# A change to a kernel

A Trainium2 kernel in raw Bass. Each change is traced through the code before it is run; then its result is given, and at the end why.

## The inputs

From the reference program:

~~~python
D_MODEL = 1024
BATCH = 1
SEQ = 512
DEPTH = 1
N_HEADS = 8
N_KV_GROUPS = 2
GROUP_SIZE = N_HEADS // N_KV_GROUPS
HEAD_DIM = 64
NSA_WIDTH = N_HEADS * HEAD_DIM
KV_WIDTH = N_KV_GROUPS * HEAD_DIM
CMP_STRIDE = 16
CMP_BLOCK = 2 * CMP_STRIDE
CMP_HIDDEN = 256
SEL_BLOCK = 64
SEL_PER_CMP = SEL_BLOCK // CMP_STRIDE
N_SELECT = 16
WINDOW = 512
Q_BLOCK = 128
LRU_WIDTH = 512
LRU_BLOCKS = 8
LRU_BLOCK_DIM = LRU_WIDTH // LRU_BLOCKS
CONV_WIDTH = 4
LRU_C = 8.0
N_BUCKETS = 32
MAX_DISTANCE = 128
N_BRANCHES = 2
EPS = 1e-6
NEG = -1e30
FORCE_SCORE = 1e9
IN_SIZES = (NSA_WIDTH, 6 * KV_WIDTH, NSA_WIDTH, 3 * N_HEADS, LRU_WIDTH, LRU_WIDTH, N_BRANCHES * D_MODEL)
D_IN = NSA_WIDTH + 6 * KV_WIDTH + NSA_WIDTH + 3 * N_HEADS + LRU_WIDTH + LRU_WIDTH + N_BRANCHES * D_MODEL
M_HEADS = 4
M_HEAD_DIM = 128
M_WIDTH = M_HEADS * M_HEAD_DIM
CHUNK = 64
D_HEADS = 4
D_HEAD_DIM = 64
D_V_DIM = 2 * D_HEAD_DIM
D_WIDTH = D_HEADS * D_V_DIM
ROPE_THETA = 500000.0
ROPE_DIM = D_HEAD_DIM // 4
def setup_inputs(seed=0):
    out = dict(first_inputs(seed))
    for name, value in second_inputs(seed + 1).items():
        if name != "x":
            out[name + "_2"] = value
    return out
def setup_inputs(seed=0):
    import zlib
    import numpy as np
    out = dict(_drawn_inputs(seed))
    spreads = {}
    factors = {'q_norm_gain': 7.312,
     'k_norm_gain': 5.484,
     'cmp_b1': 7.085,
     'lru_ba': 8.0,
     'lru_bx': 8.0,
     'norm1_w_2': 6.824,
     'b_igate_2': 64.0,
     'conv_b_2': 57.942,
     'mlstm_norm_w_2': 5.03,
     'q_norm_w_2': 8.0,
     'k_norm_w_2': 8.0,
     'lam_q1_2': 64.0,
     'lam_k1_2': 64.0,
     'lam_q2_2': 8.0,
     'lam_k2_2': 8.0,
     'subln_w_2': 4.897,
     'norm2_w_2': 2.866,
     'b_rg_2': 6.79,
     'b_re_2': 5.318}
    for name, (base, spread) in spreads.items():
        noise = np.random.default_rng([zlib.crc32(name.encode()), seed]).standard_normal(out[name].shape)
        drawn = base * np.exp(spread * noise) if base else spread * noise
        out[name] = __import__('jax').numpy.asarray(drawn.astype(out[name].dtype))
    for name, factor in factors.items():
        out[name] = (out[name] * factor).astype(out[name].dtype)
    return out
~~~

## The kernel

This version passes the check below. Parts that the changes do not touch are left out, as marked.

~~~python
import numpy as np
import concourse.bass as bass
from concourse import mybir
F32 = mybir.dt.float32
I32 = mybir.dt.int32
U32 = mybir.dt.uint32
ALU = mybir.AluOpType
ACT = mybir.ActivationFunctionType
AX = mybir.AxisListType
S, D = 512, 1024
NT = 4
NEG = -1e30
EPS = 1e-6
NX = 32
NP = NX // 2
# ... lines 16 to 64 left out
    def __init__(self, sem, step=1):
        self.sem, self.step, self.n, self.values = sem, step, 0, {}
    def up(self, *name):
        self.n += self.step
        self.values[name] = self.n
        return self.sem, self.step
    def at(self, *name):
        return self.sem, self.values.get(name, 0)
# ... lines 73 to 75 left out
        self.free, self.filled = (free, n), (full, 1)
        self.full, self.read, self.out = (full, n + 1), (free, 1), (free, n + 1)
# ... lines 78 to 84 left out
    def take(self, lo, hi, *name):
        i = self.turn.get((lo, hi), lo)
        self.turn[lo, hi] = lo + (i + 1 - lo) % (hi - lo)
        u = self.uses[name] = Use(self.aps[i], self.fulls[i], self.frees[i], self.n[i])
        self.n[i] += 1
        return u
    def use(self, *name):
        return self.uses.get(name) or Use(self.aps[0], self.fulls[0], self.frees[0], 0)
# ... lines 93 to 95 left out
    def wait_ge(self, sem, value):
        if self.seen.get(str(sem), 0) < value:
            self.e.wait_ge(sem, value)
            self.seen[str(sem)] = value
# ... lines 100 to 102 left out
    def take(self, *a, **k):
        return self
# ... lines 105 to 114 left out
def build(nc, A, out, CD, COFF, CSMALL):
    counts = []
    def sig(*names, step=1):
        made = [Count(nc.alloc_semaphore(n), step) for n in names]
        counts.extend(made)
        return made if len(made) > 1 else made[0]
# ... lines 121 to 123 left out
    X = sbuf("X", NT * D)
    HT = sbuf("HT", 8 * S)
    COLA, COLB = sbuf("COLA", 96), sbuf("COLB", 128)
    GBC = sbuf("GBC", 2048)
    SM = sbuf("SM", 2720)
    WIQ = sbuf("W0", 4160)
    W = [WIQ[:, 0:4096]] + [sbuf(f"W{i}", 4096) for i in range(1, 4)]
    AR = 22552
    AN = sbuf("AN", AR)
    B = Banks([nc.alloc_psum_tensor(f"PS{i}", [128, 512], F32).ap() for i in range(8)],
              [nc.alloc_semaphore(f"bank{i}_full") for i in range(8)],
              [nc.alloc_semaphore(f"bank{i}_free") for i in range(8)])
# ... lines 136 to 144 left out
    xs = X.rearrange("p (i d) -> p i d", i=NT)
    hT = HT.rearrange("p (c t) -> p c t", c=8)
    ident, ones = k("ident"), k("ones")
    eps, one = k("eps"), k("one")
    def tile(i):
        return slice(i * 128, (i + 1) * 128)
    def wv(slot, kc, nw):
        return W[slot][:, 0:kc * nw].rearrange("p (c n) -> p c n", c=kc)
    def wsrc(w, n0, nw):
        return w.rearrange("(c p) n -> p c n", p=128)[:, :, n0:n0 + nw]
# ... lines 155 to 190 left out
    DEN, DM, DRS, SUB = small(4), small(64), small(16), small(1)
# ... lines 192 to 204 left out
    GL = area(2048).rearrange("p (c t) -> p c t", c=4)
    PBo = o
    PB = [area(512) for _ in range(4)]
    TY = area(512)
    RG = area(2048).rearrange("p (c t) -> p c t", c=4)
    GN = area(2048).rearrange("p (c t) -> p c t", c=4)
# ... lines 211 to 217 left out
    B2 = area(2048).rearrange("p (h k) -> p h k", h=8)
    BC = area(4 * 248).rearrange("p (i h c) -> p i h c", i=4, h=8)
    MISC = AN[:, 21984:22552]
    MT1 = AN[:, KVo:KVo + 4096].rearrange("p (c t) -> p c t", c=8)
    IG1 = GBC.rearrange("p (c t) -> p c t", c=4)
# ... lines 223 to 225 left out
    glf = GL.rearrange("p c t -> p (c t)")
# ... lines 227 to 229 left out
    flip, flips = MISC[:, 0:128], MISC[:, 128:256]
    ROWA, ROWB = AN[:, 6144:6272], AN[:, 6272:6400]
    BCT = AN[:, QRo:QRo + 1024].rearrange("p (g t) -> p g t", g=2)
    xn1 = AN[:, KVo:KVo + 4096].rearrange("p (i d) -> p i d", i=NT)
    rgf = RG.rearrange("p c t -> p (c t)")
    RAWU = [rgf[:, 516 * n:516 * n + 516] for n in range(2)]
    B1R, HIDT = TY[0:1, 0:512], TY[:, 0:256]
    PCT = [PB[3], TY]
    YT = QT
# ... lines 239 to 248 stand in the diff
    KM = area(2048).rearrange("p (c t) -> p c t", c=4)
    VA = area(4 * 516).rearrange("p (i h d) -> p i h d", i=4, h=4)
    OM = area(2048).rearrange("p (i d) -> p i d", i=4)
    QDR = area(2048).rearrange("p (i d) -> p i d", i=4)
    KDR = area(2048).rearrange("p (i d) -> p i d", i=4)
# ... lines 254 to 278 left out
    half_t = [hT[:, 4 * a:4 * a + 4, 256 * b:256 * b + 256] for a in range(2) for b in range(2)]
    TS = [X[:, 1024 * n:1024 * n + 1024].rearrange("p (c t) -> p c t", c=4) for n in range(4)]
    WH = [[W[s][:, 1024 * x:1024 * x + 1024].rearrange("p (c f) -> p c f", c=4) for x in range(3)] for s in range(2)]
# ... lines 282 to 284 left out
    P1C, U2, U3, U4 = ([SQ2[:, 1024 * n + 256 * x:1024 * n + 256 * x + 256] for n in range(2)] for x in range(4))
# ... lines 286 to 312 left out
    NE = len(WE)
# ... lines 314 to 331 left out
    consts_in, gain_in, line_in, rows_in, w2c_in, small_in, bd_in, bars_in, wr_in, more_in = sig(
# ... lines 333 to 337 left out
    ring = sig(*[f"ring{i}_in" for i in range(4)], step=16)
# ... lines 339 to 350 left out
    lru_act, lru_dve, gate_act = sig("lru_act", "lru_dve", "gate_act")
    sel_act, sel_dve = sig("sel_act", "sel_dve")
# ... lines 353 to 358 stand in the diff
    qk_dve, qk_act, set_dve = sig("qk_dve", "qk_act", "set_dve")
    set_act = sig("set_act")
# ... lines 361 to 365 left out
    def sp_x(sp, ws):
        for i in range(NT):
            sp.dma_start(xs[:, i, :], A["x"][0, tile(i), :]).then_inc(*x_in[i].up())
        sp.dma_start(MISC[:, 0:256], CD[:, CSMALL + 2048:CSMALL + 2304]).then_inc(*more_in.up())
# ... lines 370 to 377 left out
        for name, src, cnt in (
                ("conv_w", A["conv_w"].rearrange("j (r c) -> (j r) c", c=128), 16),
                ("conv_b", r128(A["conv_b"]), 4), ("lru_ba", r128(A["lru_ba"]), 4),
                ("lru_bx", r128(A["lru_bx"]), 4), ("lam", r128(A["lru_lambda"]), 4),
                ("b1", A["cmp_b1"].rearrange("k (r c) -> (k r) c", c=128), 4),
                ("pe", A["cmp_pe"].rearrange("k (j u) d -> (k j) (u d)", u=2), 32)):
            pool.dma_start(ROWA[n:n + cnt, :], src).then_inc(*rows_in.up())
            n += cnt
        for src, cnt in ((A["q_norm_gain"].rearrange("(a d) -> a d", a=1), 1), (A["k_norm_gain"], 3)):
# ... lines 387 to 391 left out
        for src, cnt in (
                (A["norm1_w_2"].rearrange("a (r c) -> (a r) c", c=128), 8),
                (A["norm2_w_2"].rearrange("a (r c) -> (a r) c", c=128), 8),
                (A["conv_w_2"].rearrange("a j (r c) -> (a j r) c", c=128), 32),
                (A["conv_b_2"].rearrange("a (r c) -> (a r) c", c=128), 8),
                (A["subln_w_2"], 1), (A["mlstm_norm_w_2"][0], 4),
# ... lines 398 to 536 left out
    def pe_tokens(pe, wp, name, slot, nw, tiles=range(NT)):
# ... lines 538 to 801 left out
        def step(n, ins):
            ins.then_inc(*spl_dve.up(n))
            wd.wait_ge(*spl_dve.at(n))
# ... lines 805 to 839 left out
        turn("lam", dve.tensor_scalar(LV[0:1, 3:4], LV[0:1, 2:3], -LAM0, None, ALU.add))
    PAIRS = [(i, br, r) for i in range(NT) for br in range(2) for r in range(4)]
    UNITS = [(i, br, 4 * g + r) for i, br, r in PAIRS for g in range(2)]
    NU = len(UNITS)
    STEPS = NU + 6
    EARLY = 8
    ATT_PARTS = 16
# ... lines 847 to 873 left out
    def pe_compressed(pe, wp, i, x):
        ph = x - 4
# ... lines 876 to 893 left out
    def pe_values(pe, wp, p):
# ... lines 895 to 906 left out
        for j in range(i + 1):
            for g in range(2):
                gr = slice(64 * g, 64 * g + 64)
# ... lines 910 to 913 left out
    def pe_ada(pe, wp, p):
        kind, quarter = divmod(PARTS[p], 4)
        a = ada_sum(p)
        u = B.take(0, 8, "ada", p) if p < EARLY else B.take(6, 7, "ada", p) if p < ATT_PARTS else B.take(6, 8, "ada", p)
# ... lines 918 to 928 stand in the diff
            t.then_inc(*u.filled)
    PARTS = [nb for kind in (0, 1, 3, 4, 2, 5) for nb in range(4 * kind, 4 * kind + 4)]
    def pe_attention(pe, wp):
        for step in range(STEPS):
            p, r = ada_at(step)
            if r == 2 and EARLY < p <= ATT_PARTS:
                pe_ada(pe, wp, p - 1)
# ... lines 936 to 953 left out
            if 0 <= step - 4 < NU:
# ... lines 955 to 959 left out
                    t = pe.transpose(u.ap[:, tile(j)], PU[(step - 4) % 5][:, tile(j)], ident)
# ... lines 961 to 969 stand in the diff
    av_pe, sc_dve, sc_pool = sig("values_pe", "scale_dve", "scale_pool")
    def wait_pt(w, u):
        if u >= 0:
            p = u // 2
            w.wait_ge(*(B.use("acc", PAIRS[p][0]).full if p % 8 == 7 else av_pe.at(p)))
    def act_lru(act, wa, step):
        if step < 4:
# ... lines 977 to 979 left out
            wa.wait_ge(*ada_dve.at(EARLY - 2, 7))
            act.activation(GL[:, m, :], RG[:, m, :], ACT.Tanh, scale=SPN[:, m:m + 1]).then_inc(*lru_act.up("tanh", m))
            wa.wait_ge(*lru_act.at("tanh", m))
            act.activation(RG[:, m, :], RG[:, m, :], ACT.Exp, scale=SPL[:, m:m + 1]).then_inc(*lru_act.up("a", m))
        if step == 12:
            wa.wait_ge(*lru_dve.at("t", 3))
            act.activation(glf, glf, ACT.Sqrt, scale=2.0).then_inc(*lru_act.up("root"))
        if step == 33:
            wa.wait_ge(*B.use("gl", 3).out)
            act.activation(glf, glf, ACT.Silu).then_inc(*lru_act.up("gl"))
# ... lines 990 to 1038 left out
    def dve_compressed(dve, wd, i, x):
        ph = x - 4
# ... lines 1041 to 1066 left out
    def act_compressed(act, wa, i, x):
        ph = x - 4
# ... lines 1069 to 1079 left out
        for step in range(STEPS):
# ... lines 1081 to 1106 left out
        for step in range(NU + 2):
# ... lines 1108 to 1125 left out
    def dve_ada(dve, wd, p, lo, hi):
        a = ada_sum(p)
        s = ada_stage(p)
        wt = EADA[p % 2] if p < EARLY else STAGE[s].rearrange("p (c n) -> p c n", c=8)
        for c in range(lo, hi):
            if p < EARLY:
                wd.wait_ge(*early_ada_in[p % 2].at(p))
            elif c % 4 == 0:
                wd.wait_ge(*(part_in[c // 4].at(p) if p < ATT_PARTS else stage_in[s].at(p)))
            if c == 0:
                if p < 4:
                    wd.wait_ge(*B.use("xT", 3, 1).full)
                elif p < EARLY:
                    wd.wait_ge(*B.use("ada", p - 4).full)
                elif p < EARLY + 2:
                    wd.wait_ge(*av_pe.at(12))
                elif p == ATT_PARTS:
                    wd.wait_ge(*B.use("acc", 3).full)
                else:
                    wd.wait_ge(*B.use("ada", p - 2 if p < ATT_PARTS else p - 3).full)
                dve.tensor_scalar(a, wt[:, 0, :], ca["c2"][:, 0:1], None, ALU.mult).then_inc(*ada_dve.up(p, 0))
            else:
# ... lines 1148 to 1162 stand in the diff
            kx = {0: 0, 1: 1, 3: 2, 4: 3}[kind]
            wd.wait_ge(*u.full)
            dve.tensor_tensor(MODC[:, kx, 2 * quarter:2 * quarter + 2], u.ap[:, 0:2], cb["bada"][:, 2 * PARTS[p]:2 * PARTS[p] + 2],
                              ALU.add).then_inc(*u.read)
    def dve_attention(dve, wd):
        for step in range(STEPS):
            p, r = ada_at(step)
            if r == 3 and EARLY < p <= ATT_PARTS:
# ... lines 1171 to 1182 left out
            if step < NU:
                i, br, h = UNITS[step]
                n = (i + 1) * 128
                lo = max(0, n - 256)
# ... lines 1187 to 1203 left out
    def dve_scale(dve, wd, p):
# ... lines 1205 to 1212 left out
        dve.tensor_tensor(rs, rs, fv(SG[:, i, c:c + 1], [[4, 2]]), ALU.mult).then_inc(*sc_dve.up(p, "gate"))
# ... lines 1214 to 1219 left out
    def sp_merge1(sp, ws):
        wada = A["w_ada_2"][0].rearrange("(c p) n -> p c n", p=128)
        ws.wait_ge(*lru_dve.at("t", 3))
        for g in range(2):
            sp.dma_start(wv(0, 4, 1024)[64 * g:64 * g + 64],
                         A["w_proj_a"][256 * g:256 * g + 256, :].rearrange("(r d) n -> d r n", d=64)).then_inc(*ring[0].up("pa"))
        ws.wait_ge(*B.use("gl", 3).full)
        sp.dma_start(wv(1, 4, 1024), wsrc(A["w_proj_b"], 0, 1024)).then_inc(*ring[1].up("pb"))
        for half in range(2):
            ws.wait_ge(*B.use(("ga0", "ga1")[half], 3).full)
# ... lines 1230 to 1274 stand in the diff
            wp.wait_ge(*lru_dve.at("y", 3))
# ... lines 1276 to 1282 stand in the diff
            wp.wait_ge(*B.use("acc", 3).out)
# ... lines 1284 to 1347 stand in the diff
            wp.wait_ge(*u.free)
            wp.wait_ge(*on_dve.at(name, "xn", i))
            for c4 in range(4):
                t = pe.transpose(u.ap[:, tile(c4)], xn[:, i, tile(4 * q + c4)], ident)
            t.then_inc(*u.filled)
    def act_out(act, wa, name, xn, i, summed):
        wa.wait_ge(*summed)
        act.activation(xn[:, i, :], xs[:, i, :], ACT.Square, accum_out=SS[:, i:i + 1]).then_inc(*on_act.up(name, "sum", i))
        wa.wait_ge(*on_act.at(name, "sum", i))
        act.activation(RS[:, i:i + 1], SS[:, i:i + 1], ACT.Sqrt, bias=eps, scale=1.0 / D).then_inc(*on_act.up(name, "root", i))
    def act_turn_x(act, wa, name, kx, i):
        u = B.use(name, i, 1)
        wa.wait_ge(*mod_dve.at("scale", 3))
        wa.wait_ge(*u.full)
        for c4 in range(4):
            c = 4 + c4
            t = act.activation(hT[:, c, tile(i)], u.ap[:, tile(c4)], ACT.Identity,
                               scale=MODC[:, kx + 1, c:c + 1], bias=MODC[:, kx, c:c + 1])
        t.then_inc(*u.read)
    def dve_norm_x(dve, wd, name, xn, i):
        wd.wait_ge(*on_act.at(name, "root", i))
        dve.reciprocal(RS[:, i:i + 1], RS[:, i:i + 1]).then_inc(*on_dve.up(name, "rs", i))
        wd.wait_ge(*on_dve.at(name, "rs", i))
        dve.tensor_scalar(xn[:, i, :], xs[:, i, :], RS[:, i:i + 1], None, ALU.mult).then_inc(*on_dve.up(name, "xn", i))
    def dve_turn_x(dve, wd, name, kx, i):
        u = B.use(name, i, 0)
        wd.wait_ge(*mod_dve.at("scale", 3))
        wd.wait_ge(*u.full)
        for c4 in range(4):
# ... lines 1377 to 1421 stand in the diff
        sp.dma_start(wv(1, 8, 512), wsrc(w2in, 1024, 512)).then_inc(*ring[1].up("va"))
        ws.wait_ge(*B.use("cm0", 4).full)
        sp.dma_start(wv(3, 8, 512), wsrc(w2in, 1536, 512)).then_inc(*ring[3].up("om"))
# ... lines 1425 to 1432 stand in the diff
    slot_of = {name: (slot, ws_) for name, slot, ws_, _ in HALVES}
    def half_w(slot):
        w = wv(slot, 8, 512)
        return [w[:, 4 * b:4 * b + 4, 256 * a:256 * a + 256] for a in range(2) for b in range(2)]
    def half_dst(name):
        if name == "kd":
# ... lines 1439 to 1449 left out
    def pool_block2(pool, wg):
        def step(n, ins):
            ins.then_inc(*win2_pool.up(*n))
            wg.wait_ge(*win2_pool.at(*n))
        b11, b12, b21, b22 = half_t
        wait_hT2(wg, 3)
        for i, (a, b) in enumerate(((b12, b11), (b22, TS[0]), (b22, b12), (b21, TS[1]))):
            wg.wait_ge(*x_spilled[i].at())
            wg.wait_ge(*on_act.at("xT2", "sum", i))
            wg.wait_ge(*on_dve.at("xT2", "xn", i))
            step(("T", i + 1), pool.tensor_tensor(TS[i], a, b, ALU.subtract))
        earlier = None
        for name, slot, place, _ in HALVES:
            a11, a12, a21, a22 = half_w(slot)
# ... lines 1464 to 1470 stand in the diff
                wg.wait_ge(*B.use(earlier, 6).full)
                wg.wait_ge(*B.use(earlier, 5).full)
            step((name, 1), pool.tensor_tensor(s1, a21, a22, ALU.add))
            step((name, 2), pool.tensor_tensor(s2, s1, a11, ALU.subtract))
            if name in ("cm1", "va"):
                wg.wait_ge(*B.use(earlier, 3).full)
            step((name, 4), pool.tensor_tensor(s4, a12, s2, ALU.subtract))
            step((name, 3), pool.tensor_tensor(a21, a11, a21, ALU.subtract))
            earlier = name
    def pe_half(pe, wp, name, x):
        _, slot, place, tokens = [h for h in HALVES if h[0] == name][0]
        a11, a12, a21, a22 = half_w(slot)
        b11, b12, b21, b22 = half_t
        s1, s2, s4 = WH[place]
# ... lines 1485 to 1488 left out
        wp.wait_ge(*ring[slot].at(name))
        wait_hT2(wp, 3)
        if x in (6, 5, 7, 4):
            wp.wait_ge(*win2_pool.at("T", {5: 1, 6: 2, 7: 3, 4: 4}[x]))
        if x in (6, 5, 3, 7):
            wp.wait_ge(*win2_pool.at(name, {6: 2, 5: 1, 3: 4, 7: 3}[x]))
        for half in range(2):
# ... lines 1496 to 1506 left out
    def dve_half(dve, wd, name, x):
        c11, c12, c21, c22 = half_dst(name)
# ... lines 1509 to 1521 left out
            dve.tensor_tensor(c12, v, c21, ALU.add).then_inc(*win2_dve.up(name, "U4"))
# ... lines 1523 to 1534 left out
    def pe_tokens2(pe, wp, name, slot, i, lo=0, hi=8):
        u = B.take(lo, hi, name, i)
        wp.wait_ge(*u.free)
        wp.wait_ge(*ring[slot].at(name))
# ... lines 1539 to 1542 left out
    def pe_qd(pe, wp, i):
        u = [B.take(0, 8, "qd", i, n) for n in range(2)]
        wp.wait_ge(*u[0].free)
        wp.wait_ge(*u[1].free)
        wp.wait_ge(*ring[0].at("qd"))
        wait_hT2(wp, i)
        w = WIQ.rearrange("p (c n) -> p c n", c=8)
        for c in range(8):
            for n in range(2):
                t = pe.matmul(u[n].ap[:, 0:260], hT[:, c, tile(i)], w[:, c, 260 * n:260 * n + 260], start=c == 0, stop=c == 7)
                if c == 7:
                    t.then_inc(*u[n].filled)
    def act_qd(act, wa, i):
        u = B.use("qd", i, 0)
        wa.wait_ge(*u.full)
        act.activation(IFT[:, i, :], u.ap[:, 0:8], ACT.Copy)
        act.activation(QDR[:, i, 0:252], u.ap[:, 8:260], ACT.Copy).then_inc(*u.read)
        u = B.use("qd", i, 1)
# ... lines 1561 to 1567 stand in the diff
        for n, name in enumerate(("i", "f")):
            u = B.take(0, 8, name)
# ... lines 1570 to 1587 left out
        for n, src in enumerate((QDR, KDR)):
            for h in range(4):
# ... lines 1590 to 1592 left out
                for i in range(NT):
                    t = pe.transpose(u.ap[:, tile(i)], src[:, i, tile(h)], ident)
# ... lines 1595 to 1597 left out
        wa.wait_ge(*qk_dve.at(mm_, 3))
        act.activation(v, v, ACT.Silu).then_inc(*qk_act.up(mm_))
# ... lines 1600 to 1606 stand in the diff
        u = B.use("i")
        wa.wait_ge(*u.full)
        wa.wait_ge(*small_in.at())
        act.activation(IG, u.ap[0:4, :], ACT.Identity, bias=BIF[0:4, 0:1]).then_inc(*u.read)
        wa.wait_ge(*mt_dve.at("m", 7))
# ... lines 1612 to 1655 left out
    def dve_rotate(dve, wd, n):
        src = (QDR, KDR)[n]
        sv = src.rearrange("p i (h d) -> p (i h) d", d=64)
        s4 = src.rearrange("p i (h d) -> p i h d", d=64)
# ... lines 1660 to 1823 left out
    def pe_om(pe, wp, step):
        i, quarter = divmod(step, 4)
# ... lines 1826 to 1876 left out
        for step in range(ND + 3):
# ... lines 1878 to 1907 left out
        for step in range(ND + 3):
# ... lines 1909 to 1937 left out
    def dve_difference(dve, wd, u):
# ... lines 1939 to 1941 left out
        s0, s1 = DM[:, c8 + 2:c8 + 3], DM[:, c8 + 6:c8 + 7]
# ... lines 1943 to 1946 left out
        dve.scalar_tensor_tensor(out=s1, in0=s1, scalar=NLAM, in1=s0, op0=ALU.mult, op1=ALU.mult).then_inc(*diff_dve.up("s1", u))
# ... lines 1948 to 1951 left out
        for step in range(ND + 3):
# ... lines 1953 to 2020 left out
        def step(n, ins):
            ins.then_inc(*win_pool.up(*n))
            wg.wait_ge(*win_pool.at(*n))
# ... lines 2024 to 2044 left out
        a11, a12, a21, a22 = gate_w(g, n)
        b11, b12, b21, b22 = half_t
        s1, s2, s4 = gate_sums(g, n)
# ... lines 2048 to 2085 left out
        dve.tensor_tensor(U4[n], u.ap[:, 0:256], U2[n], ALU.add).then_inc(*win_dve.up(g, n, "U4"))
# ... lines 2087 to 2257 left out
                pool.tensor_tensor(PRE[i], PRE[i - 1], O1[:, i - 1, :], ALU.add).then_inc(*pre_pool.up(i, "half"))
# ... lines 2259 to 2353 left out
        xv = xs[:, i, n * 512:(n + 1) * 512]
# ... lines 2355 to 2373 left out
        dve.tensor_scalar(BS[:, i:i + 1], SS2[:, 2 * i:2 * i + 1], 1.0 / D, EPS, ALU.mult, ALU.add).then_inc(*on_dve.up("half", i))
# ... lines 2375 to 2456 left out
        then("s1", dve.tensor_reduce(G2, LX, AX.X, ALU.add))
# ... lines 2458 to 2499 left out
    def wait_place(w, m, half=1):
        if m >= 3 * NP + NE:
            t, kind = divmod(m - NE - 3 * NP, 2)
            w.wait_ge(*(B.use("dn", NP + t, 1).full if kind else B.use("gu", NP + t).full))
        elif m >= NE:
            e, kind = divmod(m - NE, 3)
# ... lines 2506 to 2522 left out
    def sp_expert(sp, ws, m, halves=(0, 1)):
        e, kind = divmod(m, 3)
        for n in halves:
            wait_place(ws, m, n)
            if kind < 2:
                src = (wg_, wu_)[n][expert_of(e, kind)].rearrange("(p c) f -> p (c f)", c=8)
            else:
                src = wd_[expert_of(e, n)].rearrange("(p c) d -> p (c d)", c=2)
# ... lines 2531 to 2813 left out
        ws = Waits(sp)
# ... lines 2815 to 2827 left out
    def pool_program(pool):
        wg = Waits(pool)
        pool_loads(pool, wg)
# ... lines 2831 to 2837 stand in the diff
        pool_before(pool, wg)
        pool_tiles(pool, wg, 0, NP)
# ... lines 2840 to 2850 left out
        wp = Waits(pe)
# ... lines 2852 to 2891 left out
        wa = Waits(act)
# ... lines 2893 to 2924 left out
        wd = Waits(dve)
# ... lines 2926 to 2981 left out
    A = {}
    for name in NAMES:
        shape, dt = shapes[name]
        A[name] = nc.dram_tensor(f"in_{name}", shape, dt, kind="ExternalInput").ap()
# ... lines 2986 to 3001 left out
~~~

## The check

Each version is built for the chip and then run in the instruction-level simulator with its race detector on. The run must end, and the outputs must be finite and agree with the reference within bounds. A version can fail by a data race, a semaphore race, a deadlock, NaN or inf, wrong values, a read of memory that it has not written, or a refusal by the build. The simulator fills memory that was never written with NaN and refuses most reads of bytes that still belong to an earlier tile. The race detector takes semaphore waits and drains, with what follows from them, as order. Queue order serves between TensorE's matmuls and transposes, except in the row-tile case below; on another engine it does not order a compute instruction's write after an earlier compute instruction's read, whatever the distance. It also counts as data races, when nothing orders them, two engines on one PSUM bank and 32-partition quadrant, reads included; two matmuls from different row tiles of one tiling mode into one bank and quadrant; and two Pool instructions in which different Q7 cores both read or both write the same 16 partitions, the cores being counted from each operand's start partition. A wait on an engine's compute instruction covers its earlier compute instructions. Most reads of SBUF or PSUM bytes last written under another tensor's name are refused, padding included.

## Change 1, to the kernel above

~~~diff
--- before.py
+++ after.py
@@ -239,10 +239,16 @@
     qrf = QR.rearrange("p i d -> p (i d)")
     PU = [PB[0], PB[1], PB[2], qrf[:, 1024:1536], qrf[:, 1536:2048]]
     PT = PT + [qrf[:, 0:512], qrf[:, 512:1024]]
-    ACC = [MISC[:, 0:256], MISC[:, 256:512]]
+    ACC = [MISC[:, 56:312], MISC[:, 312:568]]
     BAR = AN[:, PBo + 1024:PBo + 2048]
     STAGE = [glf, SQ, QR.rearrange("p i d -> p (i d)"), B2.rearrange("p h k -> p (h k)")]
     w1in, w2in = A["w_in"], A["w_in_2"][0]
+    quarters = [MT1[:, 4 * a:4 * a + 4, 256 * b:256 * b + 256] for a in range(2) for b in range(2)]
+    GS = [B2.rearrange("p h k -> p (h k)").rearrange("p (c n) -> p c n", c=4), GL, GN]
+    OS = [W[1][:, 2048 * x:2048 * x + 2048].rearrange("p (c n) -> p c n", c=4) for x in range(2)] + [GN]
+    OT = [a.rearrange("p (c t) -> p c t", c=4) for a in
+          (AN[:, 20992:22016], HT[:, 0:1024], HT[:, 1024:2048], HT[:, 2048:3072])]
+    OU = [rgf[:, 1024 * n:1024 * n + 1024].rearrange("p (j d) -> p j d", j=2) for n in range(2)]
     xn2 = AN[:, 0:4096].rearrange("p (i d) -> p i d", i=NT)
     o = 0
     QM = area(2048).rearrange("p (c t) -> p c t", c=4)
@@ -353,6 +359,9 @@
     max_dve = sig("max_dve")
     ada_dve, mod_dve = sig("ada_dve", "mod_dve")
     sg_act, mt_dve = sig("sigmoid_act", "mt_dve")
+    bars_dve, gate7_pool, gate7_dve, out7_pool, out7_dve = sig(
+        "bars_dve", "gate7_pool", "gate7_dve", "out7_pool", "out7_dve")
+    x_again = sig(*[f"x{i}_again" for i in range(NT)], step=16)
     res_dve, on_act, on_dve = sig("res_dve", "on_act", "on_dve")
     if_act, if_dve = sig("if_act", "if_dve")
     rot_act, rot_dve = sig("rot_act", "rot_dve")
@@ -918,11 +927,8 @@
         wp.wait_ge(*u.free)
         wp.wait_ge(*ada_dve.at(p, 7))
         if kind in (2, 5):
-            p0 = 32 * (kind // 3)
-            wp.wait_ge(*bars_in.at())
-            pe.matmul(u.ap[:, 0:256], ones, a, start=True, stop=False)
-            pe.matmul(u.ap[:, 0:256], ones[p0:p0 + 1, :], BAR[p0:p0 + 1, 256 * quarter:256 * quarter + 256],
-                      start=False, stop=True).then_inc(*u.filled)
+            wp.wait_ge(*bars_dve.at(p))
+            pe.matmul(u.ap[:, 0:256], ones, a, start=True, stop=True).then_inc(*u.filled)
         else:
             for j in range(2):
                 t = pe.matmul(u.ap[:, j:j + 1], a[:, tile(j)], ones[:, 0:1], start=True, stop=True)
@@ -961,9 +967,9 @@
                 t.then_inc(*u.filled)
             if step >= 7 and step % 2:
                 pe_values(pe, wp, (step - 7) // 2)
-            if step > NU:
-                pe_merge1_part(pe, wp, (0, 1, 2, 4, 5)[step - NU - 1])
-        u = B.take(0, 8, "lam")
+            if NU < step <= NU + 4:
+                pe_gate7(pe, wp, *((1, 0), (1, 1), (2, 0), (2, 1))[step - NU - 1])
+        u = B.take(6, 7, "lam")
         wp.wait_ge(*u.free)
         wp.wait_ge(*rope_dve.at("lam"))
         pe.matmul(u.ap[:, 0:1], ones[0:1, :], LV[0:1, 3:4], start=True, stop=True).then_inc(*u.filled)
@@ -1148,15 +1154,20 @@
                 wd.wait_ge(*ada_dve.at(p, c - 1))
                 dve.scalar_tensor_tensor(out=a, in0=wt[:, c, :], scalar=ca["c2"][:, c:c + 1], in1=a,
                                          op0=ALU.mult, op1=ALU.add).then_inc(*ada_dve.up(p, c))
+        kind, quarter = divmod(PARTS[p], 4)
+        if hi == 8 and kind in (2, 5):
+            r = slice(32 * (kind // 3), 32 * (kind // 3) + 1)
+            wd.wait_ge(*bars_in.at())
+            wd.wait_ge(*ada_dve.at(p, 7))
+            dve.tensor_tensor(a[r, :], a[r, :], BAR[r, 256 * quarter:256 * quarter + 256], ALU.add).then_inc(*bars_dve.up(p))
     def ada_stage(p):
-        return 0 if p < ATT_PARTS else (p - ATT_PARTS) % 4
+        return 0 if p < ATT_PARTS else 2 + p % 2
     def dve_mod(dve, wd, p):
         kind, quarter = divmod(PARTS[p], 4)
         u = B.use("ada", p)
         if kind in (2, 5):
             o0 = (kind // 3) * 1024 + quarter * 256
-            for m in range(2 + 2 * (kind // 3)):
-                wd.wait_ge(*sg_act.at("pre", m))
+            wd.wait_ge(*sg_act.at("ga", 0))
             wd.wait_ge(*u.full)
             dve.tensor_copy(GBC[:, o0:o0 + 256], u.ap[:, 0:256]).then_inc(*u.read)
         else:
@@ -1230,45 +1241,79 @@
             sp.dma_start(wv(2 + half, 8, 512), wsrc(w1in, 3864 + 512 * half, 512)).then_inc(*ring[2 + half].up("gb", half))
         for p in range(ATT_PARTS, 24):
             s = ada_stage(p)
-            if p < ATT_PARTS + 4:
-                if s == 0:
-                    ws.wait_ge(*ada_dve.at(p - 1, 7))
-                if s == 1:
-                    ws.wait_ge(*B.use("acc", 3).out)
-                if s == 2:
-                    ws.wait_ge(*B.use("acc", 3).full)
-                if s == 3:
-                    ws.wait_ge(*max_dve.at("max", NU - 1))
+            if p == ATT_PARTS:
+                ws.wait_ge(*B.use("acc", 3).full)
+            elif p == ATT_PARTS + 1:
+                ws.wait_ge(*gate7_pool.at("S", 3))
+                ws.wait_ge(*B.use("g7", 2, 1).full)
+                sp.dma_start(wv(2, 8, 512), wsrc(A["w_out"], 0, 512)).then_inc(*ring[2].up("wo", 0))
+                ws.wait_ge(*B.use("g7", 5, 1).full)
             else:
-                ws.wait_ge(*ada_dve.at(p - 4, 7))
+                ws.wait_ge(*ada_dve.at(p - 2, 7))
             sp.dma_start(STAGE[s].rearrange("p (c n) -> p c n", c=8),
                          wada[:, :, 256 * PARTS[p]:256 * PARTS[p] + 256]).then_inc(*stage_in[s].up(p))
-        for n in range(2):
-            ws.wait_ge(*B.use("gb", 4 * n + 3).full)
-            sp.dma_start(wv(2 + n, 8, 512), wsrc(A["w_out"], 512 * n, 512)).then_inc(*ring[2 + n].up("wo", n))
-    def ada_step(p, half):
-        return 1 + (2 * (p - ATT_PARTS) + half) * 25 // (2 * (24 - ATT_PARTS))
+            if p == ATT_PARTS + 1:
+                ws.wait_ge(*B.use("g7", 4, 1).full)
+                sp.dma_start(wv(3, 8, 512), wsrc(A["w_out"], 512, 512)).then_inc(*ring[3].up("wo", 1))
+                for i in range(NT):
+                    sp.dma_start(xs[:, i, :], A["x"][0, tile(i), :]).then_inc(*x_again[i].up())
+    def pool_gate7(pool, wg):
+        def step(n, ins):
+            ins.then_inc(*gate7_pool.up(*n))
+            wg.wait_ge(*gate7_pool.at(*n))
+        wg.wait_ge(*B.use("xT", 3, 0).out)
+        wg.wait_ge(*B.use("xT", 3, 1).out)
+        b11, b12, b21, b22 = half_t
+        for i, (a, b) in enumerate(((b12, b11), (b22, TS[0]), (b22, b12), (b21, TS[1]))):
+            step(("T", i + 1), pool.tensor_tensor(TS[i], a, b, ALU.subtract))
+    def pool_gate7_weights(pool, wg):
+        def step(n, ins):
+            ins.then_inc(*gate7_pool.up(*n))
+            wg.wait_ge(*gate7_pool.at(*n))
+        (a11, a12), (a21, a22) = half_rows(2), half_rows(3)
+        s1, s2, s4 = GS
+        wg.wait_ge(*ring[2].at("gb", 0))
+        wg.wait_ge(*ring[3].at("gb", 1))
+        wg.wait_ge(*max_dve.at("max", NU - 1))
+        step(("S", 1), pool.tensor_tensor(s1, a21, a22, ALU.add))
+        wg.wait_ge(*ada_dve.at(ATT_PARTS - 1, 7))
+        step(("S", 2), pool.tensor_tensor(s2, s1, a11, ALU.subtract))
+        step(("S", 3), pool.tensor_tensor(a21, a11, a21, ALU.subtract))
+        wg.wait_ge(*B.use("acc", 3).out)
+        step(("S", 4), pool.tensor_tensor(s4, a12, s2, ALU.subtract))
+    def half_rows(slot):
+        w = wv(slot, 8, 512)
+        return w[:, 0:4, :], w[:, 4:8, :]
+    def pe_gate7(pe, wp, x, pair):
+        (a11, a12), (a21, a22) = half_rows(2), half_rows(3)
+        b11, b12, b21, b22 = half_t
+        s1, s2, s4 = GS
+        s, t, lo, hi = {1: (a11, b11, 0, 2), 2: (a12, b21, 2 + 5 * pair, 3 + 5 * pair), 6: (s2, TS[1], 3, 5), 5: (s1, TS[0], 0, 6),
+                        7: (a21, TS[2], 0, 6), 4: (a22, TS[3], 0, 6), 3: (s4, b22, 0, 6)}[x]
+        u = B.take(lo, hi, "g7", x, pair)
+        wp.wait_ge(*u.free)
+        wp.wait_ge(*ring[2].at("gb", 0))
+        wp.wait_ge(*ring[3].at("gb", 1))
+        if x in (6, 5, 7, 4):
+            wp.wait_ge(*gate7_pool.at("T", {5: 1, 6: 2, 7: 3, 4: 4}[x]))
+        if x in (6, 5, 3, 7):
+            wp.wait_ge(*gate7_pool.at("S", {6: 2, 5: 1, 3: 4, 7: 3}[x]))
+        for h in range(2):
+            for c in range(4):
+                m = pe.matmul(u.ap[:, 256 * h:256 * h + 256], s[:, c, tile(2 * pair + h)], t[:, c, :], start=c == 0, stop=c == 3)
+        m.then_inc(*u.filled)
+    def pair_of(u):
+        return u.ap.rearrange("p (m t) -> p m t", m=2)
+    ORDER_B = (4, 5, 6, 7, 0, 1, 2, 3)
+    CHAIN_B, CHAIN_A = {0: 18, 2: 19, 4: 20, 6: 21}, {0: 22, 2: 23}
+    ADA_B, ADA_A = {0: 16, 1: 17, 2: 18, 4: 19, 6: 20}, {0: 21, 2: 22, 4: 23}
     def pe_merge1(pe, wp):
-        for step in range(3, 32):
-            if step not in (4, 5):
-                pe_merge1_part(pe, wp, step)
-            if step == 3:
+        for x in (6, 5, 7, 4, 3):
+            for pair in range(2):
+                pe_gate7(pe, wp, x, pair)
+            if x == 6:
                 pe_ada(pe, wp, ATT_PARTS - 1)
-            for p in range(ATT_PARTS, 24):
-                if step == ada_step(p, 1) + 3:
-                    pe_ada(pe, wp, p)
-    def pe_merge1_part(pe, wp, step):
-        m, ph = divmod(step, 4)
-        half, mh = divmod(m, 4)
-        if ph < 2:
-            u = B.take(0, 6, "gb", m) if ph == 0 else B.use("gb", m)
-            wp.wait_ge(*u.free)
-            wp.wait_ge(*ring[2 + half].at("gb", half))
-            for c in range(4 * ph, 4 * ph + 4):
-                t = pe.matmul(u.ap, wv(2 + half, 8, 512)[:, c, tile(mh)], hT[:, c, :], start=c == 0, stop=c == 7)
-            if ph == 1:
-                t.then_inc(*u.filled)
-        elif ph == 2:
+        for n, m in enumerate(ORDER_B):
             u = B.take(0, 6, "pb", m)
             wp.wait_ge(*u.free)
             wp.wait_ge(*ring[1].at("pb"))
@@ -1276,7 +1321,9 @@
             for c in range(4):
                 t = pe.matmul(u.ap, wv(1, 4, 1024)[:, c, tile(m)], UC[:, c, :], start=c == 0, stop=c == 3)
             t.then_inc(*u.filled)
-        else:
+            if n in ADA_B:
+                pe_ada(pe, wp, ADA_B[n])
+        for m in range(8):
             u = B.take(0, 6, "pa", m)
             wp.wait_ge(*u.free)
             wp.wait_ge(*ring[0].at("pa"))
@@ -1284,64 +1331,106 @@
             for c in range(4):
                 t = pe.matmul(u.ap, wv(0, 4, 1024)[:, c, tile(m)], YT[:, c, :], start=c == 0, stop=c == 3)
             t.then_inc(*u.filled)
+            if m in ADA_A:
+                pe_ada(pe, wp, ADA_A[m])
     def act_merge1(act, wa):
         for n, kind in enumerate((2, 5)):
             wa.wait_ge(*B.use("pT", NU - 1).full)
             wa.wait_ge(*av_pe.at(28))
             act.dma_start(BAR[32 * n:32 * n + 1, :], A["b_ada_2"][:, kind * 1024:(kind + 1) * 1024]).then_inc(*bars_in.up())
-        for step in range(32):
-            m, ph = divmod(step, 4)
-            if ph == 1:
-                u = B.use("gb", m)
-                wa.wait_ge(*u.full)
-                if m:
-                    wa.wait_ge(*B.use("pb", m - 1).out)
-                act.activation(PB[1], u.ap, ACT.Sigmoid).then_inc(*u.read)
-            if ph == 3:
-                half, mh = divmod(m, 4)
-                wa.wait_ge(*B.use(("ga0", "ga1")[half], mh).out)
-                if m:
-                    wa.wait_ge(*mt_dve.at("m", m - 1))
-                act.activation(PB[0], (IG1, RG)[half][:, mh, :], ACT.Sigmoid).then_inc(*sg_act.up("pre", m))
+        def gate(a, b, pair):
+            v = quarters[2 * a + b][:, 2 * pair:2 * pair + 2]
+            act.activation(v, v, ACT.Sigmoid).then_inc(*sg_act.up("gb", a, b, pair))
+        c11 = quarters[0]
+        wa.wait_ge(*B.use("acc", 3).full)
+        for pair in range(2):
+            u = B.use("g7", 1, pair)
+            wa.wait_ge(*u.full)
+            act.activation(c11[:, 2 * pair:2 * pair + 2], pair_of(u), ACT.Copy).then_inc(*u.read)
+        wa.wait_ge(*B.use("ga1", 3).out)
+        act.activation(rgf, rgf, ACT.Sigmoid).then_inc(*sg_act.up("ga", 1))
+        wa.wait_ge(*B.use("g7", 6, 1).full)
+        act.activation(glf, GBC, ACT.Sigmoid).then_inc(*sg_act.up("ga", 0))
+        for pair in range(2):
+            wa.wait_ge(*B.use("g7", 2, pair).out)
+            gate(0, 0, pair)
+        for pair in range(2):
+            wa.wait_ge(*B.use("g7", 5, pair).out)
+            gate(1, 1, pair)
+        for pair in range(2):
+            wa.wait_ge(*B.use("g7", 4, pair).out)
+            gate(1, 0, pair)
+        for pair in range(2):
+            wa.wait_ge(*B.use("g7", 3, pair).out)
+            gate(0, 1, pair)
+    def dve_gate7(dve, wd, x):
+        c11, c12, c21, c22 = quarters
+        for pair in range(2):
+            r = slice(2 * pair, 2 * pair + 2)
+            u = B.use("g7", x, pair)
+            v = pair_of(u)
+            wd.wait_ge(*u.full)
+            if x == 6:
+                wd.wait_ge(*B.use("g7", 1, pair).out)
+                dve.tensor_tensor(c21[:, r], v, c11[:, r], ALU.add).then_inc(*u.read)
+            if x == 2:
+                wd.wait_ge(*B.use("g7", 6, pair).out)
+                dve.tensor_tensor(c11[:, r], v, c11[:, r], ALU.add).then_inc(*u.read)
+            if x == 5:
+                wd.wait_ge(*B.use("g7", 6, pair).out)
+                dve.tensor_tensor(c12[:, r], v, c21[:, r], ALU.add).then_inc(*gate7_dve.up("U4", pair))
+            if x == 7:
+                wd.wait_ge(*gate7_dve.at("U4", pair))
+                dve.tensor_tensor(c21[:, r], v, c21[:, r], ALU.add).then_inc(*u.read)
+                wd.wait_ge(*u.out)
+                u = B.use("g7", 5, pair)
+                dve.tensor_tensor(c22[:, r], pair_of(u), c21[:, r], ALU.add).then_inc(*u.read)
+            if x == 4:
+                wd.wait_ge(*B.use("g7", 5, pair).out)
+                dve.tensor_tensor(c21[:, r], v, c21[:, r], ALU.add).then_inc(*u.read)
+            if x == 3:
+                wd.wait_ge(*gate7_dve.at("U4", pair))
+                dve.tensor_tensor(c12[:, r], v, c12[:, r], ALU.add).then_inc(*u.read)
     def dve_merge1(dve, wd):
-        for step in range(32):
-            m, ph = divmod(step, 4)
-            if ph == 2:
-                u = B.use("pb", m)
-                wd.wait_ge(*B.use("gb", m).out)
-                wd.wait_ge(*u.full)
-                dve.tensor_tensor(MT1[:, m, :], u.ap, PB[1], ALU.mult).then_inc(*u.read)
-                wd.wait_ge(*u.out)
-            if ph == 3:
-                u = B.use("pa", m)
-                wd.wait_ge(*sg_act.at("pre", m))
-                wd.wait_ge(*u.full)
-                dve.tensor_tensor(PB[0], u.ap, PB[0], ALU.mult).then_inc(*u.read)
-                wd.wait_ge(*u.out)
-                dve.tensor_tensor(MT1[:, m, :], MT1[:, m, :], PB[0], ALU.add).then_inc(*mt_dve.up("m", m))
-            if step == 3:
-                dve_mod(dve, wd, ATT_PARTS - 1)
-            for p in range(ATT_PARTS, 24):
-                if step == ada_step(p, 1) + 4:
-                    dve_mod(dve, wd, p)
-            for p in range(ATT_PARTS, 24):
-                for half in range(2):
-                    if step == ada_step(p, half):
-                        dve_ada(dve, wd, p, 4 * half, 4 * half + 4)
+        dve_gate7(dve, wd, 6)
+        dve_gate7(dve, wd, 2)
+        dve_mod(dve, wd, ATT_PARTS - 1)
+        dve_gate7(dve, wd, 5)
+        dve_ada(dve, wd, 16, 0, 8)
+        dve_gate7(dve, wd, 7)
+        dve_gate7(dve, wd, 4)
+        dve_ada(dve, wd, 17, 0, 8)
+        dve_gate7(dve, wd, 3)
+        for n, m in enumerate(ORDER_B):
+            a, q = divmod(m, 4)
+            u = B.use("pb", m)
+            wd.wait_ge(*u.full)
+            for b in range(2):
+                wd.wait_ge(*sg_act.at("gb", a, b, q // 2))
+            dve.tensor_tensor(MT1[:, m, :], u.ap, MT1[:, m, :], ALU.mult).then_inc(*u.read)
+            if n - 1 in ADA_B:
+                dve_mod(dve, wd, ADA_B[n - 1])
+            if n in CHAIN_B:
+                dve_ada(dve, wd, CHAIN_B[n], 0, 8)
+        for m in range(8):
+            half, mh = divmod(m, 4)
+            u = B.use("pa", m)
+            wd.wait_ge(*sg_act.at("ga", half))
+            wd.wait_ge(*u.full)
+            g = (GL, RG)[half][:, mh, :]
+            dve.tensor_tensor(g, u.ap, g, ALU.mult).then_inc(*u.read)
+            wd.wait_ge(*u.out)
+            wd.wait_ge(*B.use("pb", m).out)
+            dve.tensor_tensor(MT1[:, m, :], MT1[:, m, :], g, ALU.add).then_inc(*mt_dve.up("m", m))
+            if m - 1 in ADA_A:
+                dve_mod(dve, wd, ADA_A[m - 1])
+            if m in CHAIN_A:
+                dve_ada(dve, wd, CHAIN_A[m], 0, 8)
         for kx, nm in ((1, "n1"), (3, "n2")):
             wd.wait_ge(*B.use("ada", 23).out)
             dve.tensor_scalar(MODC[:, kx, :], MODC[:, kx, :], 1.0, None, ALU.add).then_inc(*mod_dve.up("one", kx))
             wd.wait_ge(*mod_dve.at("one", kx))
             dve.tensor_tensor(MODC[:, kx, :], MODC[:, kx, :], cb[nm], ALU.mult).then_inc(*mod_dve.up("scale", kx))
-    def pe_out(pe, wp, name, slots, src, i):
-        for n in range(2):
-            u = B.take(0, 8, name, i, n)
-            wp.wait_ge(*u.free)
-            wp.wait_ge(*ring[slots[n]].at(name, n))
-            for c in range(8):
-                wp.wait_ge(*mt_dve.at("m", c))
-                t = pe.matmul(u.ap, src[:, c, tile(i)], wv(slots[n], 8, 512)[:, c, :], start=c == 0, stop=c == 7)
-            t.then_inc(*u.filled)
     def pe_turn_x(pe, wp, name, xn, i):
         for q in range(2):
             u = B.take(0, 8, name, i, q)
@@ -1377,45 +1466,137 @@
             t = dve.tensor_scalar(hT[:, c4, tile(i)], u.ap[:, tile(c4)], MODC[:, kx + 1, c4:c4 + 1], MODC[:, kx, c4:c4 + 1],
                                   ALU.mult, ALU.add)
         t.then_inc(*u.read)
+    def pool_out7(pool, wg):
+        def step(n, ins):
+            ins.then_inc(*out7_pool.up(*n))
+            wg.wait_ge(*out7_pool.at(*n))
+        (a11, a12), (a21, a22) = half_rows(2), half_rows(3)
+        b11, b12, b21, b22 = quarters
+        s1, s2, s4 = OS
+        wg.wait_ge(*ring[2].at("wo", 0))
+        wg.wait_ge(*ring[3].at("wo", 1))
+        wg.wait_ge(*B.use("pb", 3).full)
+        step(("S", 1), pool.tensor_tensor(s1, a21, a22, ALU.add))
+        step(("S", 2), pool.tensor_tensor(s2, s1, a11, ALU.subtract))
+        wg.wait_ge(*B.use("g7", 3, 1).full)
+        step(("S", 3), pool.tensor_tensor(a21, a11, a21, ALU.subtract))
+        wg.wait_ge(*mt_dve.at("m", 3))
+        step(("T", 1), pool.tensor_tensor(OT[0], b12, b11, ALU.subtract))
+        wg.wait_ge(*mt_dve.at("m", 7))
+        step(("T", 2), pool.tensor_tensor(OT[1], b22, OT[0], ALU.subtract))
+        step(("T", 3), pool.tensor_tensor(OT[2], b22, b12, ALU.subtract))
+        step(("T", 4), pool.tensor_tensor(OT[3], b21, OT[1], ALU.subtract))
+        step(("S", 4), pool.tensor_tensor(s4, a12, s2, ALU.subtract))
+        for j in range(2):
+            wg.wait_ge(*x_again[2 + j].at())
+            wg.wait_ge(*B.use("wo", 6, j).out)
+            xv = xs[:, 2 + j, 0:512]
+            step(("c12", j), pool.tensor_tensor(xv, xv, OU[0][:, j, :], ALU.add))
+        for j in range(2):
+            wg.wait_ge(*B.use("wo", 7, j).out)
+            xv = xs[:, 2 + j, 512:1024]
+            step(("c22", j), pool.tensor_tensor(xv, xv, OU[1][:, j, :], ALU.add))
+    def pe_out7(pe, wp, x, j):
+        (a11, a12), (a21, a22) = half_rows(2), half_rows(3)
+        b11, b12, b21, b22 = quarters
+        s1, s2, s4 = OS
+        s, t = {1: (a11, b11), 2: (a12, b21), 6: (s2, OT[1]), 7: (a21, OT[2]), 4: (a22, OT[3]), 5: (s1, OT[0]), 3: (s4, b22)}[x]
+        u = B.take(0, 8, "wo", x, j)
+        wp.wait_ge(*u.free)
+        wp.wait_ge(*ring[2].at("wo", 0))
+        wp.wait_ge(*ring[3].at("wo", 1))
+        if x in (6, 5, 7, 4):
+            wp.wait_ge(*out7_pool.at("T", {5: 1, 6: 2, 7: 3, 4: 4}[x]))
+        if x in (6, 5, 3, 7):
+            wp.wait_ge(*out7_pool.at("S", {6: 2, 5: 1, 3: 4, 7: 3}[x]))
+        for c in range(4):
+            wp.wait_ge(*mt_dve.at("m", c if x == 1 else 4 + c))
+            m = pe.matmul(u.ap, t[:, c, tile(j)], s[:, c, :], start=c == 0, stop=c == 3)
+        m.then_inc(*u.filled)
     def pe_out1(pe, wp):
-        for i in range(NT):
-            pe_out(pe, wp, "wo", (2, 3), MT1, i)
-            if i:
-                pe_turn_x(pe, wp, "xT2", xn2, i - 1)
-        pe_qd(pe, wp, 0)
-        pe_turn_x(pe, wp, "xT2", xn2, 3)
+        for x in (1, 2, 6, 7, 4, 5):
+            for j in range(2):
+                pe_out7(pe, wp, x, j)
+        for j in range(2):
+            pe_turn_x(pe, wp, "xT2", xn2, j)
+            pe_out7(pe, wp, 3, j)
+        for j in range(2):
+            pe_qd(pe, wp, j)
+            pe_turn_x(pe, wp, "xT2", xn2, 2 + j)
     def act_out1(act, wa):
-        for i in range(NT):
-            if i == 0:
-                wa.wait_ge(*B.use("pb", 7).full)
-            act_out(act, wa, "xT2", xn2, i, B.use("wo", i, 1).out)
-            if i:
-                act_turn_x(act, wa, "xT2", 0, i - 1)
+        wa.wait_ge(*mt_dve.at("m", 7))
+        for j in range(2):
+            u = B.use("wo", 1, j)
+            wa.wait_ge(*u.full)
+            act.activation(OU[0][:, j, :], u.ap, ACT.Copy).then_inc(*u.read)
+        wa.wait_ge(*B.use("pb", 3).full)
+        for i in range(2):
+            act_out(act, wa, "xT2", xn2, i, B.use("wo", 4, i).out)
+        wa.wait_ge(*B.use("wo", 4, 1).full)
+        for i in range(2):
+            act_turn_x(act, wa, "xT2", 0, i)
+        act_out(act, wa, "xT2", xn2, 2, B.use("wo", 3, 0).out)
         act_qd(act, wa, 0)
+        act_out(act, wa, "xT2", xn2, 3, B.use("wo", 3, 1).out)
+        act_turn_x(act, wa, "xT2", 0, 2)
+        act_qd(act, wa, 1)
         act_turn_x(act, wa, "xT2", 0, 3)
+    def dve_out7(dve, wd, x, j):
+        u = B.use("wo", x, j)
+        x11, x12, x21, x22 = (xs[:, 2 * b + j, 512 * a:512 * a + 512] for a in range(2) for b in range(2))
+        wd.wait_ge(*u.full)
+        if x == 1:
+            wd.wait_ge(*x_again[j].at())
+            wd.wait_ge(*u.out)
+            dve.tensor_tensor(x11, x11, OU[0][:, j, :], ALU.add).then_inc(*out7_dve.up("x11", j))
+        if x == 2:
+            wd.wait_ge(*out7_dve.at("x11", j))
+            dve.tensor_tensor(x11, x11, u.ap, ALU.add).then_inc(*u.read)
+        if x == 6:
+            wd.wait_ge(*out7_dve.at("x11", j))
+            dve.tensor_tensor(OU[0][:, j, :], u.ap, OU[0][:, j, :], ALU.add).then_inc(*u.read)
+        if x == 7:
+            wd.wait_ge(*B.use("wo", 6, j).out)
+            dve.tensor_tensor(OU[1][:, j, :], u.ap, OU[0][:, j, :], ALU.add).then_inc(*u.read)
+            wd.wait_ge(*u.out)
+            dve.tensor_tensor(x21, x21, OU[1][:, j, :], ALU.add).then_inc(*out7_dve.up("x21", j))
+        if x == 4:
+            wd.wait_ge(*out7_dve.at("x21", j))
+            dve.tensor_tensor(x21, x21, u.ap, ALU.add).then_inc(*u.read)
+        if x == 5:
+            wd.wait_ge(*out7_pool.at("c22", j))
+            dve.tensor_tensor(x12, x12, u.ap, ALU.add).then_inc(*out7_dve.up("x12", j))
+            dve.tensor_tensor(x22, x22, u.ap, ALU.add).then_inc(*u.read)
+        if x == 3:
+            wd.wait_ge(*out7_dve.at("x12", j))
+            dve.tensor_tensor(x12, x12, u.ap, ALU.add).then_inc(*u.read)
     def dve_out1(dve, wd):
-        for i in range(NT):
-            for n in range(2):
-                u = B.use("wo", i, n)
-                xv = xs[:, i, n * 512:(n + 1) * 512]
-                wd.wait_ge(*u.full)
-                dve.tensor_tensor(xv, xv, u.ap, ALU.add).then_inc(*u.read)
-            dve_norm_x(dve, wd, "xT2", xn2, i)
-            if i:
-                dve_turn_x(dve, wd, "xT2", 0, i - 1)
-        dve_turn_x(dve, wd, "xT2", 0, 3)
+        for x in (1, 2, 6, 7, 4):
+            for j in range(2):
+                dve_out7(dve, wd, x, j)
+        for j in range(2):
+            dve_norm_x(dve, wd, "xT2", xn2, j)
+        for j in range(2):
+            dve_out7(dve, wd, 5, j)
+        for j in range(2):
+            dve_turn_x(dve, wd, "xT2", 0, j)
+            dve_out7(dve, wd, 3, j)
+        for j in range(2):
+            dve_norm_x(dve, wd, "xT2", xn2, 2 + j)
+            dve_turn_x(dve, wd, "xT2", 0, 2 + j)
     def wait_hT2(w, i):
         w.wait_ge(*B.use("xT2", i, 0).out)
         w.wait_ge(*B.use("xT2", i, 1).out)
     def sp_block2(sp, ws):
         ws.wait_ge(*B.use("pa", 7).full)
         sp.dma_start(WIQ.rearrange("p (c n) -> p c n", c=8), wsrc(w2in, 2048, 520)).then_inc(*ring[0].up("qd"))
+        ws.wait_ge(*B.use("wo", 2, 1).full)
+        ws.wait_ge(*out7_pool.at("S", 4))
+        sp.dma_start(wv(2, 8, 512), wsrc(w2in, 2568, 512)).then_inc(*ring[2].up("kd"))
+        ws.wait_ge(*B.use("wo", 4, 1).full)
+        sp.dma_start(wv(3, 8, 512), wsrc(w2in, 0, 512)).then_inc(*ring[3].up("cm0"))
         for i in range(NT - 1):
             sp_spill(sp, ws, i)
-        ws.wait_ge(*B.use("wo", 3, 0).full)
-        sp.dma_start(wv(2, 8, 512), wsrc(w2in, 2568, 512)).then_inc(*ring[2].up("kd"))
-        ws.wait_ge(*B.use("wo", 3, 1).full)
-        sp.dma_start(wv(3, 8, 512), wsrc(w2in, 0, 512)).then_inc(*ring[3].up("cm0"))
         sp_spill(sp, ws, NT - 1)
         ws.wait_ge(*B.use("kd", 4).full)
         sp.dma_start(wv(2, 8, 512), wsrc(w2in, 512, 512)).then_inc(*ring[2].up("cm1"))
@@ -1425,8 +1606,7 @@
         ws.wait_ge(*B.use("cm1", 4).full)
         sp.dma_start(wv(2, 8, 512), wsrc(w2in, 3080, 512)).then_inc(*ring[2].up("vd"))
     def sp_spill(sp, ws, i):
-        ws.wait_ge(*B.use("wo", i, 0).out)
-        ws.wait_ge(*B.use("wo", i, 1).out)
+        ws.wait_ge(*B.use("wo", 4 if i < 2 else 3, i % 2).out)
         sp.dma_start(xd[tile(i), :], xs[:, i, :]).then_inc(*x_spilled[i].up())
     win2_pool, win2_dve = sig("halves_pool", "halves_dve")
     HALVES = (("kd", 2, 1, True), ("cm0", 3, 0, False), ("cm1", 2, 0, False), ("va", 1, 0, True))
@@ -1464,7 +1644,7 @@
             s1, s2, s4 = WH[place]
             wg.wait_ge(*ring[slot].at(name))
             if name == "kd":
-                wg.wait_ge(*B.use("pb", 7).full)
+                wg.wait_ge(*B.use("wo", 5, 1).full)
             elif name == "cm0":
                 wg.wait_ge(*B.use("qd", 3, 1).full)
             else:
@@ -1561,7 +1741,6 @@
         wa.wait_ge(*u.full)
         act.activation(QDR[:, i, 252:512], u.ap[:, 0:260], ACT.Copy).then_inc(*u.read)
     def pe_block2(pe, wp):
-        pe_qd(pe, wp, 1)
         pe_qd(pe, wp, 2)
         pe_qd(pe, wp, 3)
         pe_half(pe, wp, "kd", 1)
@@ -1600,7 +1779,6 @@
     def act_block2(act, wa):
         wa.wait_ge(*B.use("acc", 3).full)
         act.activation(NMASK, k("maskqk"), ACT.Copy, scale=-1.0).then_inc(*set_act.up())
-        act_qd(act, wa, 1)
         act_qd(act, wa, 2)
         act_qd(act, wa, 3)
         act_half(act, wa, "kd")
@@ -2831,7 +3009,10 @@
         pool_line(pool, wg)
         pool_b1(pool, wg)
         pool_bd(pool, wg)
+        pool_gate7(pool, wg)
         pool_attention(pool, wg)
+        pool_gate7_weights(pool, wg)
+        pool_out7(pool, wg)
         pool_block2(pool, wg)
         pool_halves(pool, wg)
         pool_mod(pool, wg)
~~~

### Trace

1. Diff in order.
- `ACC` moves to `MISC[:, 56:312]` and `[312:568]`. New views: `quarters` (MT1), `GS` (B2, GL, GN), `OS` (W1, GN), `OT` (AN 20992:22016 and HT), `OU` (RG).
- New semaphores: `bars_dve`, `gate7_pool`, `gate7_dve`, `out7_pool`, `out7_dve`, `x_again[i]` (step 16).
- `pe_ada`: the bar matmul is removed. `dve_ada` adds the bar row to `a` instead.
- `pe_attention`: gate products 1 and 2 replace the merge parts, and "lam" takes bank 6.
- `ada_stage` becomes `2 + p % 2`. `dve_mod` waits on `sg_act.at("ga", 0)`.
- `sp_merge1`: stage loads, `wo` loads and the x reload are reordered.
- `pool_gate7`, `pool_gate7_weights`, `pe_gate7`, `act_merge1`, `dve_gate7` and `dve_merge1` form the seven-product gate.
- `pool_out7`, `pe_out7`, `dve_out7`, `act_out1` and `dve_out1` form the seven-product output, touching X, RG and W1-W3.
- `sp_block2`, `sp_spill`, the "kd" wait and the places of `pe_qd`/`act_qd` are adjusted; Pool gets three calls.

2. ACC and OT. Each ACC tile is 256 wide: 56+256=312 and 312+256=568, and MISC is 21984:22552, which is 568 wide. OT[0] spans 20992:22016, so it covers MISC columns 0:32, below ACC. Pool writes OT[0] after `mt_dve.at("m", 3)`, long after attention. The space fits.

3. Bars. `BAR[r, ...]` with r = 0 for kind 2 and 32 for kind 5 is added into row r of `a`, after `bars_in` and after `ada_dve.at(p, 7)`. The all-ones matmul sums the rows, so one row carrying the bar gives the same total. PE waits on `bars_dve.at(p)`. Both SBUF inputs start in one quadrant. This closes.

4. X as TS, then x again. `TS[n]` occupies X columns 1024n. Pool writes T1..T4, and PE reads TS for products 6, 5, 7, 4 in that order. The reload waits for `B.use("g7", 4, 1).full`. Matmuls complete in program order per the Trainium skill's TensorE page, so all TS reads are over. Pool's own reads of TS[0] and TS[1] precede T4, and PE waited for T4. This closes.

5. Stage buffers. Part 16 goes to stage 2 (QR), after acc 3 is full. Part 17 goes to stage 3 (B2), which is `GS[0]` = s1. Is s1 still read? Its readers are S2 on Pool and product 5 on PE. SP waits for `gate7_pool.at("S", 3)` and for product 5's second full. Both readers are covered.

6. The `wo` half 0 load into W2 overwrites a11 and a12. PE reads a11 in product 1 and a12 in product 2, and SP waits for `("g7", 2, 1).full`. Pool reads a11 in S2 and S3, and SP waits for S 3. Pool reads a12 in S4:
`step(("S", 4), pool.tensor_tensor(s4, a12, s2, ALU.subtract))`.
Does anything order S4 before that DMA? `gate7_pool` counts T1..T4 as 1..4 and S1, S2, S3, S4 as 5, 6, 7, 8. SP waits for 7. The next wait, on `("g7", 2, 1).full`, belongs to an attention step, and `pe_gate7` for x=2 waits for neither T nor S. Pool issues S4 only after S3 has completed and after `B.use("acc", 3).out`. So the printed waits let the W2 write overlap S4's read of a12. Count 7 plus product 2 never implies count 8.

7. The same read has a second operand, s2 = `GS[1]` = GL. Writers of GL after S2: `act_merge1` has
`wa.wait_ge(*B.use("g7", 6, 1).full)` and then `act.activation(glf, GBC, ACT.Sigmoid)`.
`glf` is all of GL. Product 6 waits for T 2 and S 2, which is gate7_pool at 6. The other ScalarE waits before it are acc 3 full, product 1's fulls and ga1 3's out. None of these comes after Pool's count 8. PE issues product 6 before product 3, the only product that waits for S 4. A bank-free wait of product 6 concerns earlier tenants of banks 3 and 4, and S4 releases no bank.

8. Could the order run the other way, with the ScalarE write before S4? S4's last wait is `acc 3` out. The acc 3 reader's lines are left out, but neither possible place orders the GL write first: ScalarE's later program is not covered by an earlier increment. Pool does not wait for `sg_act` in `pool_gate7_weights`. So the GL write and the GL read have no order. In time, S3 on Pool covers 2048 elements per partition, which the Trainium skill's GPSIMD page puts at about 4.5 us for a two-input fp32 op. S4 starts only after it, while product 6 may start right after S2, so the two can overlap in fact.

9. Gate product algebra. Product 1 goes to c11 by ScalarE; U2 = 6 + c11 goes to c21; c11 += product 2. U4 = 5 + c21 goes to c12; U3 = 7 + c21 goes back to c21; c22 = 5 + U3; c21 += product 4; c12 += product 3. The Pool operands give a22·T4 added, which suits `T4 = b21 - T2`. Signs are consistent: s4 = a12 - s2 and the third sum is a11 - a21.

10. Banks of the gate products. Product 5 takes banks from 0:6 and holds them through U4 and until product 7's second DVE operation increments `u.read`. DVE runs 6, 2, 5, 7, 4, 3 and PE runs 6, 5, 7, 4, 3. Ten uses over six banks find freed ones in the same order, and `pe_ada(15)` uses bank 6. No cycle shows in the printed lines.

11. Output products. OU[0] and OU[1] lie in RG, whose last reader precedes `mt_dve` m 7, and ScalarE waits for it. s1, s2 in W1 are written after `("pb", 3).full`, which is last in ORDER_B. s4 in GN: Pool waits for product 3's full. The kd load into W2 waits for out7_pool S 4 and `("wo", 2, 1).full`; here S 4 is named explicitly, unlike in step 6. The kd sums in W1 wait for `("wo", 5, 1).full`, after products 6 and 5.

12. Weighing. Two accesses against the same Pool instruction S4 lack an order: the sigmoid writing GL and the DMA writing W2. The race detector works from waits, so timing does not hide them. Values would be damaged only if one of the two writes really lands before S4's read is over, and the race is reported first. The forecast is a data race.

Verdict before the run: it fails with a data race (chance of passing: 6 in 100).

### Result

The version failed with a data race.

~~~text
RaceCondition: Single-core race (core 0)
READ(W2) without proper synchronization with prior op WRITE(W2) that updates ring2_in to 64, but this READ only waited on ring2_in >= 48. The prior op is SDMA packets on HWDGE queue of SP (qSPDynamicHW) engines 0,1,2,3,4,5,6,7,8,9,10,11,12,13,14,15 (#38 on engine 0).
Prior Instruction I-9820 :  SP DMACopy wait:S[bank7_full]>=25 out=[dt.float32@W2_set:[[4096, 128], [512, 8], [1, 512]]] in=[dt.float32@in_w_out_set:[[1024, 128], [131072, 8], [1, 512]]] queue=qSPDynamicHW mode=Copy oob_is_err=True cce_op=AluOpType.bypass single_packet=False ant_dge_precooked=True  update:S[ring2_in]+=16
Current Instruction I-9217 :  PL TensorTensor wait:S[bank5_free]>=12 out=[dt.float32@AN_set+8704:[[22552, 128], [1, 2048]]] in=[dt.float32@W2_set+2048:[[4096, 128], [1, 2048]], dt.float32@AN_set+2048:[[22552, 128], [1, 2048]]] op=AluOpType.subtract  update:S[gate7_pool]++1
~~~

## Trying a fix

Step 6 found this fault: I-9820, the `wo` half 0 load lifting `ring2_in` to 64, races with I-9217, S4 reading a12 in W2 after `bank5_free` 12 and only `ring2_in` 48. SP needs S 4; the GL overwrite in step 7 needs it too.

~~~diff
--- before.py
+++ after.py
@@ -1245,5 +1245,5 @@
                 ws.wait_ge(*B.use("acc", 3).full)
             elif p == ATT_PARTS + 1:
-                ws.wait_ge(*gate7_pool.at("S", 3))
+                ws.wait_ge(*gate7_pool.at("S", 4))
                 ws.wait_ge(*B.use("g7", 2, 1).full)
                 sp.dma_start(wv(2, 8, 512), wsrc(A["w_out"], 0, 512)).then_inc(*ring[2].up("wo", 0))
@@ -1351,4 +1351,5 @@
         act.activation(rgf, rgf, ACT.Sigmoid).then_inc(*sg_act.up("ga", 1))
         wa.wait_ge(*B.use("g7", 6, 1).full)
+        wa.wait_ge(*gate7_pool.at("S", 4))
         act.activation(glf, GBC, ACT.Sigmoid).then_inc(*sg_act.up("ga", 0))
         for pair in range(2):
~~~

Count 8 of `gate7_pool` now precedes both the W2 load and the sigmoid into GL, so S4 has finished reading a12 and s2. S4 waits for nothing that these two produce, only for `acc` 3 out and earlier sums, so no new cycle is expected; ScalarE already depended on S4 later through product 3. The remaining risk is a fault in the output products, which the first race may have hidden, or in left-out lines. Chance of passing: 77 in 100.

The patched version passed the check.

The pass confirms the two waits together: the W2 race is gone, and the check found no further fault in the output products, though the patched version was not run on a chip. The patch cures the fault. It gives up the overlap of S4 with the `w_out` load and with the sigmoid into `glf`. No run tested the ScalarE wait alone, so its need rests on the code.

## Why change 1 failed

The deciding rule, from the check: between two engines, semaphore waits or drains, with what follows from them, must order an overwrite after the last read. Before the change, W2's `gb` weights had matrix products as readers, and the load waited for `B.use("gb", 4 * n + 3).full`; Pool derived nothing from them. A chip could be harmed: S4 would subtract from `w_out` data, and product 3 would be wrong. How often this would happen was not measured.

The trace in hindsight. The trace's forecast was right, and step 6 decided it. Steps 7 and 8 found the GL pair by code; the patched version orders it too, but the message does not report it. Step 8 touched left-out acc 3 lines.

Four side claims are false. Step 1 says that the x reload is reordered; the diff adds it, with the new `x_again` semaphores. Step 7's list of the other ScalarE waits leaves out `B.use("pT", NU - 1).full` and `av_pe.at(28)` before the bar loads; neither depends on S4, so its conclusion stands. Step 4, "Pool's own reads of TS[0] and TS[1] precede T4": T4 itself reads TS[1], and PE's wait for T 4 covers it. Step 10, "finds freed ones in the same order": products 5 and 7 are taken as 5/0, 5/1, 7/0, 7/1 but freed as 7/0, 5/0, 7/1, 5/1. The patched version passed without a deadlock.

To carry over. When a weight slot or scratch area is refilled while another engine still derives operands from it, list every reader and check that the refill's waits, with what follows from them, come after each engine's last read, here S4 at 8 and not S3 at 7.
